# Reordering the first-layer input loads, and splitting the position DFT tiles into halves placed between the attention preparation steps

A Trainium2 kernel in raw Bass, reviewed for correctness before it was run.

## The reference

~~~python
import jax
import jax.numpy as jnp
from jax import lax
import numpy as np
D_MODEL = 1024
BATCH = 1
SEQ = 512
DEPTH = 2
GRID_W = 64
CTX_LEN = 256
EPS = 1e-6
F_GROUPS = 4
F_DIM = 64
F_WIDTH = F_GROUPS * F_DIM
MLA_HEADS = 6
MLA_Q_LORA = 192
MLA_KV_LORA = 128
MLA_NOPE = 64
MLA_ROPE = 32
MLA_V = 64
MLA_QK = MLA_NOPE + MLA_ROPE
MLA_WIDTH = MLA_HEADS * MLA_V
MLA_IN = MLA_Q_LORA + MLA_KV_LORA + MLA_ROPE
ROPE_BASE = 10000.0
Q_BLOCK = 128
GLA_HEADS = 4
GLA_DK = 48
GLA_DV = 96
GLA_GATE_RANK = 16
GLA_GATE_NORM = 16.0
GLA_CHUNK = 64
GLA_WIDTH = GLA_HEADS * GLA_DV
GLA_QK_W = GLA_HEADS * GLA_DK
GLA_IN = 2 * GLA_QK_W + 2 * GLA_WIDTH + GLA_GATE_RANK
MIX_WIDTH = F_WIDTH + MLA_WIDTH + GLA_WIDTH
IN_COLS = F_WIDTH + MLA_IN + GLA_IN
D_FF = 2816
CONV_W = 3
N_MOD = 6
kernel_name = "hybrid_fourier_mla_gla_dit_block"
def rms_norm(x, w):
    xf = x.astype(jnp.float32)
    y = xf * lax.rsqrt(jnp.mean(xf * xf, axis=-1, keepdims=True) + EPS)
    return y.astype(x.dtype) * w
def modulate(h, shift, scale):
    return h * (1 + scale) + shift
def adaln(cond, w_mod, b_mod):
    m = jax.nn.silu(cond) @ w_mod + b_mod
    return jnp.split(m, N_MOD, axis=-1)
def to_heads(t, n_heads, d):
    B, L, _ = t.shape
    return t.reshape(B, L, n_heads, d).transpose(0, 2, 1, 3)
def from_heads(t):
    B, H, L, d = t.shape
    return t.transpose(0, 2, 1, 3).reshape(B, L, H * d)
def axial_angles(n_tokens):
    rows = n_tokens // GRID_W
    row = jnp.repeat(jnp.arange(rows, dtype=jnp.float32), GRID_W)
    col = jnp.tile(jnp.arange(GRID_W, dtype=jnp.float32), rows)
    axis_dims = MLA_ROPE // 2
    inv_freq = jnp.power(ROPE_BASE, -jnp.arange(0, axis_dims, 2, dtype=jnp.float32) / axis_dims)
    return row[:, None] * inv_freq, col[:, None] * inv_freq
def rotate_half_pairs(t, ang):
    t1, t2 = jnp.split(t, 2, axis=-1)
    cos = jnp.cos(ang).astype(t.dtype)
    sin = jnp.sin(ang).astype(t.dtype)
    return jnp.concatenate([t1 * cos - t2 * sin, t1 * sin + t2 * cos], axis=-1)
def rope_part(t, ang_r, ang_c):
    t_nope, t_rope = t[..., :MLA_NOPE], t[..., MLA_NOPE:]
    t_r, t_c = jnp.split(t_rope, 2, axis=-1)
    return jnp.concatenate([t_nope, rotate_half_pairs(t_r, ang_r), rotate_half_pairs(t_c, ang_c)], axis=-1)
def fourier_mix(f):
    B, L, _ = f.shape
    fg = f.astype(jnp.float32).reshape(B, L, F_GROUPS, F_DIM)
    y = jnp.fft.fft2(fg, axes=(1, 3), norm="ortho").real
    return y.reshape(B, L, F_WIDTH).astype(f.dtype)
def mla_q(p, q_lora_norm_w, w_uq, q_norm_w, ang_r, ang_c):
    B, L, _ = p.shape
    c_q = p[..., :MLA_Q_LORA]
    q = (rms_norm(c_q, q_lora_norm_w) @ w_uq).reshape(B, L, MLA_HEADS, MLA_QK)
    q = rms_norm(q, q_norm_w).transpose(0, 2, 1, 3)
    if ang_r is not None:
        q = rope_part(q, ang_r, ang_c)
    return q
def mla_kv(p, kv_lora_norm_w, w_ukv, k_norm_w, ang_r, ang_c):
    B, L, _ = p.shape
    c_kv = p[..., MLA_Q_LORA:MLA_Q_LORA + MLA_KV_LORA]
    k_pe = p[..., MLA_Q_LORA + MLA_KV_LORA:]
    kv = (rms_norm(c_kv, kv_lora_norm_w) @ w_ukv).reshape(B, L, MLA_HEADS, MLA_NOPE + MLA_V)
    k_nope, v = kv[..., :MLA_NOPE], kv[..., MLA_NOPE:]
    k = jnp.concatenate([k_nope, jnp.broadcast_to(k_pe[:, :, None, :], (B, L, MLA_HEADS, MLA_ROPE))], axis=-1)
    k = rms_norm(k, k_norm_w).transpose(0, 2, 1, 3)
    if ang_r is not None:
        k = rope_part(k, ang_r, ang_c)
    return k, v.transpose(0, 2, 1, 3)
def blocked_attention(q, k, v):
    B, H, L, dk = q.shape
    nb = L // Q_BLOCK
    scale = MLA_QK ** -0.5
    qb = q.reshape(B, H, nb, Q_BLOCK, dk).transpose(2, 0, 1, 3, 4)
    def one_block(q_blk):
        s = jnp.einsum("bhqd,bhkd->bhqk", q_blk, k).astype(jnp.float32) * scale
        pr = jax.nn.softmax(s, axis=-1).astype(v.dtype)
        return jnp.einsum("bhqk,bhkv->bhqv", pr, v)
    ob = lax.map(one_block, qb)
    return ob.transpose(1, 2, 0, 3, 4).reshape(B, H, L, v.shape[-1])
def gla_chunked(q, k, v, g, s0):
    B, H, T, dk = q.shape
    dv = v.shape[-1]
    n = T // GLA_CHUNK
    f32 = jnp.float32
    qc = q.astype(f32).reshape(B, H, n, GLA_CHUNK, dk)
    kc = k.astype(f32).reshape(B, H, n, GLA_CHUNK, dk)
    vc = v.astype(f32).reshape(B, H, n, GLA_CHUNK, dv)
    b = jnp.cumsum(g.astype(f32).reshape(B, H, n, GLA_CHUNK, dk), axis=3)
    b_last = b[:, :, :, -1:, :]
    q_in = qc * jnp.exp(b)
    k_in = kc * jnp.exp(-b)
    k_out = kc * jnp.exp(b_last - b)
    mask = jnp.tril(jnp.ones((GLA_CHUNK, GLA_CHUNK), dtype=bool))
    a = jnp.where(mask, jnp.einsum("bhncd,bhnsd->bhncs", q_in, k_in), 0.0)
    o_intra = jnp.einsum("bhncs,bhnsv->bhncv", a, vc)
    u = jnp.einsum("bhnsd,bhnsv->bhndv", k_out, vc)
    decay = jnp.exp(b_last[:, :, :, 0, :])
    def step(s, inp):
        dec, inc = inp
        return dec[..., None] * s + inc, s
    s_fin, s_prev = lax.scan(step, s0.astype(f32), (jnp.moveaxis(decay, 2, 0), jnp.moveaxis(u, 2, 0)))
    s_prev = jnp.moveaxis(s_prev, 0, 2)
    o_inter = jnp.einsum("bhncd,bhndv->bhncv", q_in, s_prev)
    return (o_intra + o_inter).reshape(B, H, T, dv), s_fin
def gla_parts(p):
    q, k, v, gk_lr, g = jnp.split(p, [GLA_QK_W, 2 * GLA_QK_W, 2 * GLA_QK_W + GLA_WIDTH,
                                      2 * GLA_QK_W + GLA_WIDTH + GLA_GATE_RANK], axis=-1)
    return (to_heads(q, GLA_HEADS, GLA_DK) * (GLA_DK ** -0.5), to_heads(k, GLA_HEADS, GLA_DK),
            to_heads(v, GLA_HEADS, GLA_DV), gk_lr, g)
def gla_log_decay(gk_lr, w_gk, b_gk):
    g = jax.nn.log_sigmoid((gk_lr @ w_gk + b_gk).astype(jnp.float32)) / GLA_GATE_NORM
    return to_heads(g, GLA_HEADS, GLA_DK)
def gla_direction(parts_x, parts_c, w_gk, b_gk, reverse):
    flip = (lambda t: jnp.flip(t, axis=2)) if reverse else (lambda t: t)
    qx, kx, vx, lx, _ = parts_x
    qc, kc, vc, lc, _ = parts_c
    B = qx.shape[0]
    s0 = jnp.zeros((B, GLA_HEADS, GLA_DK, GLA_DV), jnp.float32)
    o_c, s_c = gla_chunked(flip(qc), flip(kc), flip(vc), flip(gla_log_decay(lc, w_gk, b_gk)), s0)
    o_x, _ = gla_chunked(flip(qx), flip(kx), flip(vx), flip(gla_log_decay(lx, w_gk, b_gk)), s_c)
    return flip(o_x), flip(o_c)
def gla_output(o, g, norm_w):
    B, H, T, dv = o.shape
    o = rms_norm(o.transpose(0, 2, 1, 3).astype(g.dtype), norm_w).reshape(B, T, H * dv)
    return o * jax.nn.silu(g)
def token_mixer(h_x, h_c, ang_r, ang_c, w_in, mla_q_lora_norm_w, mla_w_uq, mla_kv_lora_norm_w,
                mla_w_ukv, mla_q_norm_w, mla_k_norm_w, gla_w_gk_fwd, gla_b_gk_fwd, gla_w_gk_bwd,
                gla_b_gk_bwd, gla_norm_w, w_out, need_ctx_out):
    p_x = h_x @ w_in
    p_c = h_c @ w_in
    f_x, m_x, g_x = jnp.split(p_x, [F_WIDTH, F_WIDTH + MLA_IN], axis=-1)
    f_c, m_c, g_c = jnp.split(p_c, [F_WIDTH, F_WIDTH + MLA_IN], axis=-1)
    k_c, v_c = mla_kv(m_c, mla_kv_lora_norm_w, mla_w_ukv, mla_k_norm_w, None, None)
    k_x, v_x = mla_kv(m_x, mla_kv_lora_norm_w, mla_w_ukv, mla_k_norm_w, ang_r, ang_c)
    q_x = mla_q(m_x, mla_q_lora_norm_w, mla_w_uq, mla_q_norm_w, ang_r, ang_c)
    a_x = blocked_attention(q_x, jnp.concatenate([k_c, k_x], axis=2), jnp.concatenate([v_c, v_x], axis=2))
    parts_x, parts_c = gla_parts(g_x), gla_parts(g_c)
    ox_f, oc_f = gla_direction(parts_x, parts_c, gla_w_gk_fwd, gla_b_gk_fwd, False)
    ox_b, oc_b = gla_direction(parts_x, parts_c, gla_w_gk_bwd, gla_b_gk_bwd, True)
    lin_x = gla_output(ox_f + ox_b, parts_x[4], gla_norm_w)
    y_x = jnp.concatenate([fourier_mix(f_x), from_heads(a_x), lin_x], axis=-1) @ w_out
    if not need_ctx_out:
        return y_x, None
    q_c = mla_q(m_c, mla_q_lora_norm_w, mla_w_uq, mla_q_norm_w, None, None)
    a_c = blocked_attention(q_c, k_c, v_c)
    lin_c = gla_output(oc_f + oc_b, parts_c[4], gla_norm_w)
    y_c = jnp.concatenate([fourier_mix(f_c), from_heads(a_c), lin_c], axis=-1) @ w_out
    return y_x, y_c
def conv_ffn(h, w_12, conv_w, conv_b, w_down):
    u = h @ w_12
    up = jnp.pad(u, ((0, 0), (1, 1), (0, 0)))
    u = up[:, :-2] * conv_w[0] + up[:, 1:-1] * conv_w[1] + up[:, 2:] * conv_w[2] + conv_b
    a, b = jnp.split(u, 2, axis=-1)
    return (jax.nn.silu(a) * b) @ w_down
def setup_inputs(seed: int = 0) -> dict:
    key = jax.random.key(seed)
    keys = iter(jax.random.split(key, 32))
    def nrm(shape, scale):
        return jax.random.normal(next(keys), shape, jnp.float32) * scale
    def gain(shape):
        return 1.0 + 0.02 * jax.random.normal(next(keys), shape, jnp.float32)
    D = D_MODEL
    return {
        "x": nrm((BATCH, SEQ, D), 1.0),
        "c": nrm((BATCH, D), 1.0),
        "ctx": nrm((BATCH, CTX_LEN, D), 1.0),
        "c_ctx": nrm((D,), 1.0),
        "mod_w": nrm((DEPTH, D, N_MOD * D), D ** -0.5),
        "mod_b": nrm((DEPTH, N_MOD * D), 0.02),
        "norm1_w": gain((DEPTH, D)),
        "norm2_w": gain((DEPTH, D)),
        "w_in": nrm((DEPTH, D, IN_COLS), D ** -0.5),
        "mla_q_lora_norm_w": gain((DEPTH, MLA_Q_LORA)),
        "mla_w_uq": nrm((DEPTH, MLA_Q_LORA, MLA_HEADS * MLA_QK), MLA_Q_LORA ** -0.5),
        "mla_kv_lora_norm_w": gain((DEPTH, MLA_KV_LORA)),
        "mla_w_ukv": nrm((DEPTH, MLA_KV_LORA, MLA_HEADS * (MLA_NOPE + MLA_V)), MLA_KV_LORA ** -0.5),
        "mla_q_norm_w": gain((DEPTH, MLA_QK)),
        "mla_k_norm_w": gain((DEPTH, MLA_QK)),
        "gla_w_gk_fwd": nrm((DEPTH, GLA_GATE_RANK, GLA_QK_W), GLA_GATE_RANK ** -0.5),
        "gla_b_gk_fwd": nrm((DEPTH, GLA_QK_W), 0.02),
        "gla_w_gk_bwd": nrm((DEPTH, GLA_GATE_RANK, GLA_QK_W), GLA_GATE_RANK ** -0.5),
        "gla_b_gk_bwd": nrm((DEPTH, GLA_QK_W), 0.02),
        "gla_norm_w": gain((DEPTH, GLA_DV)),
        "w_out": nrm((DEPTH, MIX_WIDTH, D), MIX_WIDTH ** -0.5),
        "ffn_w_12": nrm((DEPTH, D, 2 * D_FF), D ** -0.5),
        "ffn_conv_w": nrm((DEPTH, CONV_W, 2 * D_FF), CONV_W ** -0.5),
        "ffn_conv_b": nrm((DEPTH, 2 * D_FF), 0.02),
        "ffn_w_down": nrm((DEPTH, D_FF, D), D_FF ** -0.5),
    }
def reference(x, c, ctx, c_ctx, mod_w, mod_b, norm1_w, norm2_w, w_in, mla_q_lora_norm_w, mla_w_uq,
              mla_kv_lora_norm_w, mla_w_ukv, mla_q_norm_w, mla_k_norm_w, gla_w_gk_fwd, gla_b_gk_fwd,
              gla_w_gk_bwd, gla_b_gk_bwd, gla_norm_w, w_out, ffn_w_12, ffn_conv_w, ffn_conv_b, ffn_w_down):
    ang_r, ang_c = axial_angles(x.shape[1])
    xc = ctx
    for l in range(DEPTH):
        last = l == DEPTH - 1
        sh1, sc1, g1, sh2, sc2, g2 = [m[:, None, :] for m in adaln(c, mod_w[l], mod_b[l])]
        csh1, csc1, cg1, csh2, csc2, cg2 = adaln(c_ctx, mod_w[l], mod_b[l])
        h_x = modulate(rms_norm(x, norm1_w[l]), sh1, sc1)
        h_c = modulate(rms_norm(xc, norm1_w[l]), csh1, csc1)
        y_x, y_c = token_mixer(h_x, h_c, ang_r, ang_c, w_in[l], mla_q_lora_norm_w[l], mla_w_uq[l],
                               mla_kv_lora_norm_w[l], mla_w_ukv[l], mla_q_norm_w[l], mla_k_norm_w[l],
                               gla_w_gk_fwd[l], gla_b_gk_fwd[l], gla_w_gk_bwd[l], gla_b_gk_bwd[l],
                               gla_norm_w[l], w_out[l], not last)
        x = x + g1 * y_x
        h_x = modulate(rms_norm(x, norm2_w[l]), sh2, sc2)
        x = x + g2 * conv_ffn(h_x, ffn_w_12[l], ffn_conv_w[l], ffn_conv_b[l], ffn_w_down[l])
        if not last:
            xc = xc + cg1 * y_c
            h_c = modulate(rms_norm(xc, norm2_w[l]), csh2, csc2)
            xc = xc + cg2 * conv_ffn(h_c, ffn_w_12[l], ffn_conv_w[l], ffn_conv_b[l], ffn_w_down[l])
    return x
_drawn_inputs = setup_inputs
def setup_inputs(seed=0):
    import zlib
    import numpy as np
    out = dict(_drawn_inputs(seed))
    spreads = {}
    factors = {'norm1_w': 3.37,
     'norm2_w': 2.924,
     'mla_q_lora_norm_w': 8.0,
     'mla_kv_lora_norm_w': 8.0,
     'mla_q_norm_w': 8.0,
     'mla_k_norm_w': 8.0,
     'gla_b_gk_fwd': 8.0,
     'gla_b_gk_bwd': 8.0,
     'gla_norm_w': 6.743,
     'ffn_conv_b': 3.486}
    for name, (base, spread) in spreads.items():
        noise = np.random.default_rng([zlib.crc32(name.encode()), seed]).standard_normal(out[name].shape)
        drawn = base * np.exp(spread * noise) if base else spread * noise
        out[name] = jnp.asarray(drawn.astype(out[name].dtype))
    for name, factor in factors.items():
        out[name] = (out[name] * factor).astype(out[name].dtype)
    return out
~~~

## The kernel before

This version passed the check below.

Parts that the change does not touch are left out, as marked.

~~~python
from contextlib import ExitStack
import concourse.bass as bass
import numpy as np
from concourse import mybir
F32 = mybir.dt.float32
F32R = mybir.dt.float32r
I32 = mybir.dt.int32
ALU = mybir.AluOpType
ACT = mybir.ActivationFunctionType
AX_X = mybir.AxisListType.X
DEPTH, D, NX, NC = 2, 1024, 512, 256
NT = NX + NC
P = 128
KD = D // P
EPS = 1e-6
F_DIM, F_WIDTH = 64, 256
HEADS, Q_LORA, KV_LORA, NOPE, ROPE, VDIM = 6, 192, 128, 64, 32, 64
QK = NOPE + ROPE
QH = Q_LORA // 2
GH, DK, DV, RANK, CHUNK = 4, 48, 96, 16, 64
GRID_W, ROPE_BASE, GATE_NORM = 64, 10000.0, 16.0
D_FF = 2816
NPAIR = D_FF // P
SCALE = QK ** -0.5
NCH = NT // CHUNK
EXP_LN_SET = 6
RING = 4
SPLIT = 2
PARTS = (8, 8, 6)
KOUT = 9
SLOT = KOUT * P
MCOLS = 512
MG = MCOLS // P
NBLK = 6 * D // MCOLS
BLK_A = 4
BLK_DIRECT = 2
BLK_B = NBLK - BLK_A
TILES_B = BLK_B * KD
INP_UNITS = 16
(U_CQ0, U_CQ1, U_CKV, U_K01, U_K23, U_V0, U_V1, U_V2,
 U_F0, U_F1, U_Q01, U_Q23, U_G0, U_G1, U_G2, U_G3) = range(INP_UNITS)
NSPLIT = INP_UNITS + KD + 2 * NPAIR + KD * len(PARTS)
def four_tiles(l):
    return 8 if l < DEPTH - 1 else 4
def _stream():
    order = []
    for l in range(DEPTH):
        for u in range(INP_UNITS):
            order.append(("inp", l, u))
            if l == 0:
                order += [("mod", 0, u * TILES_B // INP_UNITS + j) for j in range(TILES_B // INP_UNITS)]
        order += [("four", l, j) for j in range(four_tiles(l))]
        order += [("out", l, u) for u in range(KD)]
        for p, n in enumerate(PARTS):
            order += [("up", l, 2 * sum(PARTS[:p]) + i) for i in range(2 * n)]
            order += [("dn", l, p * KD + u) for u in range(KD)]
    return order
LOADS = _stream()
STREAM = [t for t in LOADS if t[0] != "mod"]
PART_OF = {t: g for g, t in enumerate(STREAM)}
SPLITS = [t for t in STREAM if t[0] != "four"]
SPLIT_NO = {t: n for n, t in enumerate(SPLITS)}
WHOLE_NO = {t: n for n, t in enumerate(t for t in STREAM if t[0] == "four")}
RAW_OF_SPLIT = [PART_OF[t] for t in SPLITS]
FINISH_AT = {(0, 0): (0, 1), (0, KD - 1): (2,), (1, 0): (3, 4, 5), (1, KD - 1): (6,), (2, 0): (7, 8, 9), (2, KD - 1): (10, 11)}
V_MODB, V_N1, V_N2, V_QL, V_KVL, V_QW, V_KW, V_GN, V_CONV = 0, 48, 56, 64, 66, 67, 68, 69, 70
NV = V_CONV + NPAIR * 8
def build_trunk(nc, x_t, c_t, vec, w_mod, w_inp, w_four_x, w_four_c, w_outp, w_up, w_dn0, w_dn1, w_dn2,
# ... lines 69 to 122 left out
    mfirst = [ar(f"mfirst{i}", [P, KD // 2, MCOLS], 8 * i) for i in range(2 * BLK_A)]
    msum_a = [[ar(f"msum_a{i}_{c}", [P, MCOLS], 64 + 4 * i + 2 * c) for c in range(2)] for i in range(BLK_A - BLK_DIRECT)]
    mtile_b = [ar(f"mtile_b{i}", [P, MCOLS], 111 + 2 * i) for i in range(3)]
    msum_b = [[ar(f"msum_b{i}_{c}", [P, MCOLS], 117 + 4 * i + 2 * c) for c in range(2)] for i in range(2)]
    mtile_c = [ar(f"mtile_c{i}", [P, MCOLS], 48 + 2 * i) for i in range(2)]
    msum_c = [ar(f"msum_c{i}", [P, MCOLS], o) for i, o in enumerate((52, 120, 122, 124))]
    mixfa = ar("mixfa", [P, 5, NT], 54)
    gdft = ar("gdft", [P, 6, 4 * P], 69)
# ... lines 131 to 145 left out
    kr = ar("kr", [P, NT], 75)
    qr = [ar(f"qr{i}", [P, NT], o) for i, o in enumerate((72, 108))]
    kin = [ar(f"kin{i}", [P, NT], o) for i, o in enumerate((78, 111))]
    ktok = [ar(f"ktok{i}", [P, 6, P], o) for i, o in enumerate((81, 114))]
    st = ar("st", [P, NCH, DV], 84)
    am = [ar(f"am{i}", [P, NT], 89 + 3 * i) for i in range(2)]
    osq = ar("osq", [P, NT], 95)
    ors = ar("ors", [P, NT], 98)
    ga = [ar(f"ga{i}", [P, 2 * NX], o) for i, o in enumerate((101, 117))]
    ot = ar("ot", [P, NT], 105)
    mhi = ar("mhi", [P, KOUT, NT], 69, F32R)
# ... lines 157 to 174 left out
    S_OUT = INP_UNITS
# ... lines 176 to 184 left out
        return 2 if nn and nn % 2 == 0 else 0
    KEY_TILES = (4, 5, 0, 1, 2, 3)
    KEY_BANK = (0, 2, 0, 2, 1, 3)
    def u_col(c):
        return (4 + 2 * (c % 2) + c // 2 // 3) * 512 + (c // 2 % 3) * DV
    with ExitStack() as ctx:
        ps = ctx.enter_context(nc.psum_tensor("ps", [P, 8 * 512], F32))
        def acc(s, a=0, b=NT, rows=(0, P)):
            return ps[rows[0]:rows[1], s * 1024 + a:s * 1024 + b]
        def bank(k, a=0, b=512, rows=(0, P)):
            return ps[rows[0]:rows[1], k * 512 + a:k * 512 + b]
        def sem(name):
            return ctx.enter_context(nc.semaphore(name))
        const_in, table_in, x_in, small_in, stored = (sem(n) for n in ("const_in", "table_in", "x_in", "small_in", "stored"))
        raw_in = [sem(f"raw_in{s}") for s in range(RING)]
        whole_used = sem("whole_used")
        hi_ready, lo_ready = sem("hi_ready"), sem("lo_ready")
        unit_done = sem("unit_done")
        pe_bar, act_bar, dve_bar = sem("pe_bar"), sem("act_bar"), sem("dve_bar")
        act_step, dve_step = sem("act_step"), sem("dve_step")
        mfirst_in = [sem(f"mfirst_in{i}") for i in range(2 * BLK_A)]
        mtile_b_in = [sem(f"mtile_b_in{i}") for i in range(3)]
        mtile_c_in = [sem(f"mtile_c_in{i}") for i in range(2)]
        msum_a_d, msum_b_d, mprod_b, msum_b_p = (sem(n) for n in ("msum_a_d", "msum_b_d", "mprod_b", "msum_b_p"))
        msum_c_p, blk_done, pool_step = sem("msum_c_p"), sem("blk_done"), sem("pool_step")
        ready0, csil_ready = sem("ready0"), sem("csil_ready")
        mod_ready = sem("mod_ready")
        sq_ready, sq_used, ssq_done = sem("sq_ready"), sem("sq_used"), sem("ssq_done")
        rstd_ready, xn_ready, ssum_ready, modn_ready = (sem(n) for n in ("rstd_ready", "xn_ready", "ssum_ready", "modn_ready"))
        hh_ready, h_ready = sem("hh_ready"), sem("h_ready")
        evac_a, evac_d = sem("evac_a"), sem("evac_d")
        vtr_done, vtr_a, vtr_d = sem("vtr_done"), sem("vtr_a"), sem("vtr_d")
        gd_done, gd_a, gd_d, four_done = sem("gd_done"), sem("gd_a"), sem("gd_d"), sem("four_done")
        lat_sq, lat_ssq, lat_rs, lat_n = sem("lat_sq"), sem("lat_ssq"), sem("lat_rs"), sem("lat_n")
        kpw_ready, kpe_rot, va_done, va_a, va_d = sem("kpw_ready"), sem("kpe_rot"), sem("va_done"), sem("va_a"), sem("va_d")
        q_raw, q_sq, q_ssq, rq_ready, qn_ready, q_rot = (sem(n) for n in ("q_raw", "q_sq", "q_ssq", "rq_ready", "qn_ready", "q_rot"))
        k_raw, k_sq, k_ssq, rk_ready, qk_ready = (sem(n) for n in ("k_raw", "k_sq", "k_ssq", "rk_ready", "qk_ready"))
        s_done, sc_done, mx_ready, diag_ready, row_done, row_ready = (sem(n) for n in ("s_done", "sc_done", "mx_ready", "diag_ready", "row_done", "row_ready"))
        st_done, p_exp, pv_done, o_out = sem("st_done"), sem("p_exp"), sem("pv_done"), sem("o_out")
        z_done, ls_ready, g_ready = sem("z_done"), sem("ls_ready"), sem("g_ready")
        b_done, e_ready, eo_raw, eo_ready, gq_ready, gk_ready = (sem(n) for n in ("b_done", "e_ready", "eo_raw", "eo_ready", "gq_ready", "gk_ready"))
        kt_done, ktok_ready, ud_done, st_ready, a_done, am_ready = (sem(n) for n in ("kt_done", "ktok_ready", "ud_done", "st_ready", "a_done", "am_ready"))
        go_done, osq_ready, ossq_done, ors_ready, lin_ready = (sem(n) for n in ("go_done", "osq_ready", "ossq_done", "ors_ready", "lin_ready"))
        rep_ready, kin_ready, zeroed = sem("rep_ready"), sem("kin_ready"), sem("zeroed")
        mhi_ready, mlo_ready, x_upd = sem("mhi_ready"), sem("mlo_ready"), sem("x_upd")
        center_ready, gate_ready, side_ready, silu_ready = (sem(n) for n in ("center_ready", "gate_ready", "side_ready", "silu_ready"))
        fh_ready, hidh_ready, hid_ready, kpe_sq = (sem(n) for n in ("fh_ready", "hidh_ready", "hid_ready", "kpe_sq"))
        NCONST, NTABLE, NZERO = 2, 6, 7
        class Chain:
            def __init__(self, eng, own):
                self.eng, self.own, self.n, self.off = eng, own, 0, None
            def step(self, ins):
                ins.then_inc(self.own, 1)
                self.n += 1
            def wait(self, back=0):
                n = self.n - back
                self.eng.wait_ge(self.own, n if self.off is None else self.off + n)
        block = ctx.enter_context(nc.Block())
        @block.sync
        def _(sp):
            sp.dma_start(craw[:].rearrange("p a b -> p (a b)"), c_t).then_inc(const_in, 16)
            sp.dma_start(par[:].rearrange("p a b -> p (a b)"), vec).then_inc(const_in, 16)
            def load_first(blk):
                for i in (2 * blk, 2 * blk + 1):
                    sp.dma_start(mfirst[i][:], w_mod[0, blk, :, i % 2 * (KD // 2):(i % 2 + 1) * (KD // 2), :]).then_inc(mfirst_in[i], 16)
            load_first(BLK_DIRECT)
            load_first(0)
            for i in range(2):
                k = slice(i * KD // 2, (i + 1) * KD // 2)
                sp.dma_start(xt[:, k, :], x_t[:, k, :]).then_inc(x_in, 16)
            load_first(BLK_DIRECT + 1)
            load_first(1)
            def source(what, l, i):
                if what == "inp":
                    return w_inp[l, i], KD * P
                if what == "four":
                    return (w_four_x[i], 4 * 2 * P) if i < 4 else (w_four_c[i - 4], 2 * 2 * CHUNK)
                if what == "out":
                    return w_outp[l, i], KOUT * P
                if what == "up":
                    return w_up[l, i], KD * P
                return w_dn[i // KD][l, i % KD], PARTS[i // KD] * P
            def load(g):
                if g >= RING:
                    before = STREAM[g - RING]
                    if before in WHOLE_NO:
                        sp.wait_ge(whole_used, WHOLE_NO[before] + 1)
                    else:
                        sp.wait_ge(lo_ready, SPLIT_NO[before] + 1)
                src, w = source(*STREAM[g])
                sp.dma_start(raw[g % RING][:, 0:w], src).then_inc(raw_in[g % RING], 16)
            def load_modulation(t):
                if t < 3:
                    sp.wait_ge(h_ready, KD)
                else:
                    sp.wait_ge(msum_b_d, t - 2)
                    sp.wait_ge(mprod_b, t - 2)
                sp.dma_start(mtile_b[t % 3][:], w_mod[0, BLK_A + t // KD, :, t % KD, :]).then_inc(mtile_b_in[t % 3], 16)
            g = 0
            for what, l, i in LOADS[:INP_UNITS + TILES_B]:
                while g < min(RING, INP_UNITS):
                    load(g)
                    g += 1
                if what == "mod":
                    load_modulation(i)
                elif g <= i + RING - 1 and g < INP_UNITS:
                    load(g)
                    g += 1
            while g < len(STREAM):
                what, l, i0 = STREAM[g]
                n = 0
                while g + n < len(STREAM) and STREAM[g + n] == (what, l, i0 + n) and what == "up" and \
                        STREAM[g + n - RING] == (what, l, i0 + n - RING):
                    n += 1
                rounds = n // RING
                if rounds < 2:
                    load(g)
                    g += 1
                    continue
                with sp.Fori(0, rounds) as it:
                    for s in range(RING):
                        sp.wait_ge(lo_ready, it * RING + (SPLIT_NO[STREAM[g + s - RING]] + 1))
                        sp.dma_start(raw[(g + s) % RING][:, 0:KD * P], w_up[l, it * RING + (i0 + s)]).then_inc(raw_in[(g + s) % RING], 16)
                g += rounds * RING
            sp.wait_ge(x_upd, DEPTH * KD * (1 + len(PARTS)))
            sp.dma_start(out, xt[:, :, 0:NX]).then_inc(stored, 16)
            sp.wait_ge(stored, 16)
        @block.gpsimd
        def _(pool):
            tt_ = nc.gpsimd.tensor_tensor
            pool.dma_start(ident[:], k_ident).then_inc(table_in, 16)
            pool.dma_start(tri[:].rearrange("p a b -> p (a b)"), k_tri).then_inc(table_in, 16)
            pool.dma_start(amask[:].rearrange("p a b -> p (a b)"), k_mask).then_inc(table_in, 16)
            pool.dma_start(rope[NOPE:QK, :, :].rearrange("p a b -> p (a b)"), k_rope).then_inc(table_in, 16)
            pool.dma_start(rot[NOPE:QK, :], k_rot).then_inc(table_in, 16)
            pool.dma_start(dftf[:], k_dft).then_inc(table_in, 16)
            def load_small(l):
                pool.dma_start(uq[:].rearrange("p a b -> p (a b)"), w_uq[l]).then_inc(small_in, 16)
                pool.dma_start(ukv[:], w_ukv[l]).then_inc(small_in, 16)
# ... lines 324 to 341 left out
            for l in range(1, DEPTH):
# ... lines 343 to 349 left out
                for t in range(NBLK * KD):
# ... lines 351 to 366 left out
                    for c in cs if k else ():
                        pool.wait_ge(pool_step, steps - (len(cs) - 1))
                        o = msum_c[sum_no(l, blk, c) % 4][:]
                        tt_(o, o, mprod[c][:], ALU.add).then_inc(pool_step, 1)
# ... lines 371 to 378 left out
        def _(pe):
# ... lines 380 to 386 left out
            def finish(sums, blk, bank_no):
                for g in range(MG):
                    for c, v in enumerate(sums):
                        o = bank_no * 512 + (blk * MG + g) * 2 + c
                        last = mm(ps[:, o:o + 1], v[:, g * P:(g + 1) * P], ones[:, 0:1], start=True, stop=True)
# ... lines 392 to 410 left out
            def product(s, slot, hi, lo, rows, n, arrives=None):
                for k in range(len(rows)):
                    if arrives:
                        pe.wait_ge(arrives[0], arrives[1] + k + 1)
                    ins = row_tile(s, slot, hi, lo, rows, n, k)
                ins.then_inc(unit_done, 1)
            def row_tile(s, slot, hi, lo, rows, n, k):
                r = rows[k]
                wh, wl = whi[slot][0:r, k * P:(k + 1) * P], wlo[slot][0:r, k * P:(k + 1) * P]
                for w, y in ((wh, hi), (wh, lo), (wl, hi)):
                    for a, b in chunks(n):
                        ins = mm(acc(s, a, b), w, y[0:r, k, a:b], start=(k == 0 and w is wh and y is hi),
                                 stop=(k == len(rows) - 1 and w is wl))
                return ins
            def first_two(arrived, count, hi, lo, rows, n):
                for k in range(len(rows)):
                    pe.wait_ge(arrived, count + k + 1)
                    for s in range(2):
                        ins = row_tile(s, s, hi, lo, rows, n, k)
                        if k == len(rows) - 1:
                            ins.then_inc(unit_done, 1)
            pe.wait_ge(const_in, 16 * NCONST)
            pe.wait_ge(ready0, 1)
            pe.wait_ge(csil_ready, 1)
            for l in range(DEPTH):
                n = width(l)
                if l:
                    pe.wait_ge(x_upd, l * KD * 4 - 2)
                else:
                    for blk in range(BLK_DIRECT, BLK_A):
                        direct(blk - BLK_DIRECT)
                        pe.wait_ge(msum_a_d, (blk - BLK_DIRECT + 1) * 2 * KD)
                        finish(msum_a[blk - BLK_DIRECT], blk, 7)
                sum_squares(2 * l, NT)
                pe.wait_ge(lo_ready, s_base(l) + 2)
                if l:
                    pe.wait_ge(x_upd, l * KD * 4)
                first_two(h_ready, 2 * l * KD, hhi, hlo, [P] * KD, NT)
                for u in range(2, INP_UNITS):
                    pe.wait_ge(lo_ready, s_base(l) + u + 1)
                    if u >= 3 and u % 2:
                        pe.wait_ge(evac_a, l * 10 + (u - 3) // 2 + 1)
                    elif u >= 3:
                        pe.wait_ge(evac_d, l * 6 + (u - 4) // 2 + 1 if u < 15 else l * 6 + 6)
                    product(u % 3, u % 2, hhi, hlo, [P] * KD, NT if u < U_F0 or l < DEPTH - 1 else NX)
                    blk = (u - 3) // 2
                    if l == 0 and u >= 3 and u % 2:
                        pe.wait_ge(msum_b_d, (blk + 1) * KD)
                        pe.wait_ge(msum_b_p, (blk + 1) * (KD - 1))
                        finish(msum_b[blk % 2], BLK_A + blk, 7)
                if l == 0:
                    pe.wait_ge(mod_ready, 2)
                    pe.wait_ge(table_in, 16 * NTABLE)
                barrier()
                for tt in range(6):
                    for j in range(3):
                        last = nc.tensor.transpose(bank(tt, j * P, (j + 1) * P), vt[:, j, tt * P:(tt + 1) * P], ident[:])
                    last.then_inc(vtr_done, 1)
                for tt in range(n // P):
                    if tt >= 2:
                        pe.wait_ge(gd_a if tt % 2 else gd_d, 3 * l + tt // 2)
                    for f in range(2):
                        last = mm(bank(6 + tt % 2, f * 2 * P, (f + 1) * 2 * P), ft[:, f, tt * P:(tt + 1) * P], dftf[:], start=True, stop=True)
                    last.then_inc(gd_done, 1)
                pe.wait_ge(vtr_d, 3 * l + 3)
                pe.wait_ge(vtr_a, 3 * l + 3)
                pe.wait_ge(gd_a, 3 * l + n // (2 * P))
                pe.wait_ge(gd_d, 3 * l + n // (2 * P))
                if l == 0:
                    pe.wait_ge(msum_b_d, TILES_B)
                    pe.wait_ge(msum_b_p, BLK_B * (KD - 1))
                    finish(msum_b[(BLK_B - 1) % 2], NBLK - 1, 5)
                def position_dft(blk):
                    g = PART_OF["four", l, blk]
                    pe.wait_ge(raw_in[g % RING], 16 * (g // RING + 1))
                    kt, w, first = (4, P, 0) if blk < 4 else (2, CHUNK, 4)
                    for f in range(2):
                        o = bank(f, blk * P, (blk + 1) * P) if blk < 4 else bank(2, f * NC + (blk - 4) * CHUNK, f * NC + (blk - 3) * CHUNK)
                        for k in range(kt):
                            for cs in range(2):
                                last = mm(o, gdft[:, first + k, f * 2 * P + cs * P:f * 2 * P + (cs + 1) * P],
                                          raw[g % RING][:, k * 2 * w + cs * w:k * 2 * w + (cs + 1) * w],
                                          start=(k == 0 and cs == 0), stop=(k == kt - 1 and cs == 1))
                    last.then_inc(whole_used, 1)
                def latent_squares():
                    pe.wait_ge(lat_sq, 3 * l + 2)
                    for a, b in chunks(NT):
                        mm(acc(3, a, b, (0, QH)), ones[0:QH, 0:QH], qsq[0][0:QH, a:b], start=True, stop=False)
                        last = mm(acc(3, a, b, (0, QH)), ones[0:QH, 0:QH], qsq[1][0:QH, a:b], start=False, stop=True)
                    last.then_inc(lat_ssq, 1)
                    if l == 0:
                        pe.wait_ge(mod_ready, 3)
                    pe.wait_ge(lat_sq, 3 * l + 3)
                    for a, b in chunks(NT):
                        last = mm(acc(2, a, b), ones[:], ksq[:, a:b], start=True, stop=True)
                    last.then_inc(lat_ssq, 1)
                def shared_key():
                    pe.wait_ge(kpw_ready, l + 1)
                    mm(bank(3, 0, NX, (NOPE, QK)), rot[NOPE:QK, :], kpe[NOPE:QK, 0:NX], start=True, stop=True).then_inc(kpe_rot, 1)
                def head_values():
                    pe.wait_ge(small_in, (l + 1) * 48)
                    pe.wait_ge(lat_n, 2 * l + 2)
                    for tt in range(6):
                        if tt >= 2:
                            pe.wait_ge(va_a if tt % 2 else va_d, 3 * l + tt // 2)
                        mm(bank(6 + tt % 2, 0, HEADS * VDIM), ckv[:, tt * P:(tt + 1) * P],
                           ukv[:, HEADS * NOPE:HEADS * (NOPE + VDIM)], start=True, stop=True).then_inc(va_done, 1)
                    pe.wait_ge(va_a, 3 * l + 3)
                    pe.wait_ge(va_d, 3 * l + 3)
                def prepare(h):
                    hh = l * HEADS + h
                    def query():
                        if h:
                            pe.wait_ge(qk_ready, hh)
                        for a, b in chunks(n):
                            for k in range(2):
                                last = mm(acc(3, a, b, (0, QK)), uq[:, k, h * QK:(h + 1) * QK], cq[:, k, a:b], start=(k == 0), stop=(k == 1))
                        last.then_inc(q_raw, 1)
                    def query_squares():
                        pe.wait_ge(q_sq, hh + 1)
                        for a, b in chunks(n):
                            last = mm(acc(3, a, b, (0, QK)), ones[0:QK, 0:QK], qsq[0][0:QK, a:b], start=True, stop=True)
                        last.then_inc(q_ssq, 1)
                    def key():
                        pe.wait_ge(rq_ready, hh + 1)
                        for a, b in chunks(NT):
                            last = mm(acc(3, a, b, (0, NOPE)), ukv[:, h * NOPE:(h + 1) * NOPE], ckv[:, a:b], start=True, stop=True)
                        last.then_inc(k_raw, 1)
                    def key_squares():
                        pe.wait_ge(k_sq, hh + 1)
                        for a, b in chunks(NT):
                            last = mm(acc(3, a, b, (0, QK)), ones[0:QK, 0:QK], ksq[0:QK, a:b], start=True, stop=True)
                        last.then_inc(k_ssq, 1)
                    def partner():
                        pe.wait_ge(rk_ready, hh + 1)
                        pe.wait_ge(qn_ready, hh + 1)
                        mm(acc(3, 0, NX, (NOPE, QK)), rot[NOPE:QK, :], qh[h % 2][NOPE:QK, 0:NX], start=True, stop=True).then_inc(q_rot, 1)
                    return query, query_squares, key, key_squares, partner
                pieces = [latent_squares, shared_key, head_values, *prepare(0)]
                for blk in range(four_tiles(l)):
                    position_dft(blk)
                    pieces.pop(0)()
                for piece in pieces:
                    piece()
                barrier()
                for h in range(HEADS):
                    hh = l * HEADS + h
                    q_, k_ = qh[h % 2], kh[h % 2]
                    following = iter(prepare(h + 1) if h + 1 < HEADS else ())
                    def next_piece():
                        piece = next(following, None)
                        if piece:
                            piece()
                    def scores(j, s):
                        for a, b in chunks(NT):
                            last = mm(acc(s, a, b), q_[0:QK, j * P:(j + 1) * P], k_[0:QK, a:b], start=True, stop=True)
                        last.then_inc(s_done, 1)
                    def shifted(i):
                        kt = KEY_TILES[i]
                        for a, b in chunks(n) if kt >= 4 else [(0, NX)]:
                            o = KEY_BANK[i] * 512
                            last = mm(ps[:, o + a:o + b], k_[:, kt * P:(kt + 1) * P], q_[:, a:b], start=True, stop=True)
                        last.then_inc(st_done, 1)
                    def values(i):
                        kt = KEY_TILES[i]
                        pe.wait_ge(p_exp, 6 * hh + i + 1)
                        v = vall[:, kt, h // 2, VDIM * (h % 2):VDIM * (h % 2) + P]
                        for a, b in chunks(n) if kt >= 4 else [(0, NX)]:
                            last = mm(acc(2, a, b), v, pt[:, kt, a:b], start=(i == 0), stop=(i == (5 if a == 0 else 1)))
                        if i == 5:
                            last.then_inc(pv_done, 1)
                    pe.wait_ge(qk_ready, hh + 1)
                    if h:
                        pe.wait_ge(p_exp, 6 * hh)
                    scores(0, 0)
                    scores(1, 1)
                    next_piece()
                    if h:
                        pe.wait_ge(o_out, hh)
                    scores(2, 2)
                    pe.wait_ge(mx_ready, 4 * hh + 1)
                    scores(3, 0)
                    if l < DEPTH - 1:
                        pe.wait_ge(mx_ready, 4 * hh + 2)
                        for j in range(2):
                            last = mm(acc(1, j * NC, (j + 1) * NC), q_[0:QK, NX + j * P:NX + (j + 1) * P], k_[0:QK, NX:NT], start=True, stop=True)
                        last.then_inc(sc_done, 1)
                    next_piece()
                    pe.wait_ge(diag_ready, hh + 1)
                    for a, b in chunks(n):
                        last = mm(acc(2, a, b), ones[:], diag[:].rearrange("p a b -> p (a b)")[:, a:b], start=True, stop=True)
                    last.then_inc(row_done, 1)
                    next_piece()
                    pe.wait_ge(row_ready, hh + 1)
                    shifted(0)
                    shifted(1)
                    next_piece()
                    pe.wait_ge(p_exp, 6 * hh + 1)
                    shifted(2)
                    values(0)
                    pe.wait_ge(p_exp, 6 * hh + 2)
                    shifted(3)
                    values(1)
                    next_piece()
                    shifted(4)
                    values(2)
                    shifted(5)
                    for i in range(3, 6):
                        values(i)
                for tt in range(6):
                    mm(bank(gate_bank(tt)), lr[0:RANK + 1, tt * P:(tt + 1) * P], wgk[:], start=True, stop=True).then_inc(z_done, 1)
# ... lines 622 to 689 left out
                pe.wait_ge(x_upd, l * KD * 4 + KD)
                for p, np_ in enumerate(PARTS):
                    s0, p0 = s_base(l) + s_up(p), pair_base(l, p)
                    xu = l * KD * 4 + (1 + p) * KD
# ... lines 694 to 701 left out
                    else:
                        up_pair(s0, lambda ab: pe.wait_ge(x_upd, xu - 1 + ab), 0)
                        if l < DEPTH - 1:
                            pe.wait_ge(modn_ready, l * len(PARTS) + p)
                    up_pair(s0, lambda ab: pe.wait_ge(x_upd, xu), 1)
                    with pe.Fori(1, np_ // 2) as it:
# ... lines 708 to 720 left out
                if l < DEPTH - 1:
                    pe.wait_ge(modn_ready, (l + 1) * len(PARTS))
        @block.scalar
        def _(act):
            A = nc.scalar.activation
# ... lines 726 to 780 left out
            for l in range(DEPTH):
# ... lines 782 to 835 left out
                def prepare(h):
# ... lines 837 to 851 left out
                    return query, query_rms, key, key_rms
                for piece in prepare(0):
                    piece()
                act.wait_ge(whole_used, WHOLE_NO["four", l, 3] + 1)
                copy(mixfa[:, 0, 0:NX], bank(0))
                barrier()
                for h in range(HEADS):
# ... lines 859 to 866 left out
                    if following:
                        for piece in following[:3]:
                            piece()
                    exp_of(0)
                    exp_of(1)
# ... lines 872 to 938 left out
                norm(l, 1, n)
                for p, np_ in enumerate(PARTS):
                    i0 = s_up(p) - S_OUT
                    p0 = pair_base(l, p)
# ... lines 943 to 964 left out
                    with act.Fori(1, np_ // 2) as it:
                        round_(it)
                    if p == len(PARTS) - 1 and l < DEPTH - 1:
                        exp_and_ln()
                    for u in range(KD):
                        i = i0 + 2 * np_ + u + 2
                        if u + 2 < KD:
                            high(n0 + i, np_ * P)
                        elif p < len(PARTS) - 1:
                            high(n0 + i, KD * P)
                        if p == len(PARTS) - 1 and l < DEPTH - 1:
                            square(2 * l + 2, u, NT)
        @block.vector
        def _(dve):
# ... lines 979 to 1022 left out
            def first_sum(blk, c):
                number = 2 * (blk - BLK_DIRECT) + c
                for k in range(KD):
                    if k % (KD // 2) == 0:
                        dve.wait_ge(mfirst_in[2 * blk + k // (KD // 2)], 16)
                    w, o = mfirst[2 * blk + k // (KD // 2)][:, k % (KD // 2), :], msum_a[blk - BLK_DIRECT][c][:]
                    if k == 0:
                        ts(o, w, csil[:, k, c:c + 1], None, ALU.mult).then_inc(msum_a_d, 1)
# ... lines 1031 to 1060 left out
            for c in range(2):
                first_sum(BLK_DIRECT, c)
            for c in range(2):
                first_sum(BLK_DIRECT + 1, c)
            dve.wait_ge(x_in, 32)
            for k in range(KD):
                add_square(0, k, NT)
            dve.wait_ge(blk_done, BLK_A)
            modulation(0, 0, 1, 7)
            modulation(0, 1, BLK_DIRECT, 6)
            me.step(modulation(0, BLK_DIRECT, BLK_A, 7))
            me.wait()
            norm_scale(0, 0).then_inc(mod_ready, 1)
            for l in range(DEPTH):
# ... lines 1075 to 1159 left out
                prepare(0)
                dve.wait_ge(whole_used, WHOLE_NO["four", l, 3] + 1)
                copy(mixfa[:, 1, 0:NX], bank(1))
                if l < DEPTH - 1:
                    dve.wait_ge(whole_used, WHOLE_NO["four", l, 7] + 1)
                    copy(mixfa[:, 0:2, NX:NT], bank(2).rearrange("p (f t) -> p f t", f=2))
                barrier()
# ... lines 1167 to 1270 left out
                norm(l, 1, n)
                for p, np_ in enumerate(PARTS):
                    i0 = s_up(p) - S_OUT
                    p0 = pair_base(l, p)
                    def round_(it):
                        q_at = p0 if it is None else it * 2 + p0
                        for s in range(2):
                            for ab, c in ((0, ca), (1, cb)):
# ... lines 1279 to 1290 left out
                                for a, b, _ in parts:
                                    me.wait(len(parts) - 1)
                                    ins = stt(c[s][:, a:b - 1], acc(i, a + 1, b), w2, c[s][:, a:b - 1], ALU.mult, ALU.add)
                                    if b == parts[-1][1]:
# ... lines 1295 to 1312 left out
                    for u in range(KD):
                        if u and p == len(PARTS) - 1 and l < DEPTH - 1:
                            add_square(2 * l + 2, u - 1, NT)
                        dve.wait_ge(unit_done, n0 + i0 + 2 * np_ + u + 1)
                        update(l, u, u % 3, 5, l * KD * 4 + (1 + p) * KD + u, n)
                        i = i0 + 2 * np_ + u + 2
                        if u + 2 < KD:
                            low(n0 + i, np_ * P)
                        elif p < len(PARTS) - 1:
                            low(n0 + i, KD * P)
                    if l < DEPTH - 1:
# ... lines 1324 to 1328 left out
                        last.then_inc(modn_ready, 1)
                        dve.wait_ge(modn_ready, l * len(PARTS) + p + 1)
                        if p == len(PARTS) - 1:
                            for which in range(2):
                                last = norm_scale(l + 1, which)
# ... lines 1334 to 1390 left out
def _layout(i):
# ... lines 1392 to 1404 left out
    gk = np.zeros((DEPTH, RANK + 1, GH, 2, 64), np.float32)
    for d, s in enumerate(("fwd", "bwd")):
        gk[:, :RANK, :, d, :DK] = i["gla_w_gk_" + s].reshape(DEPTH, RANK, GH, DK)
        gk[:, RANK, :, d, :DK] = i["gla_b_gk_" + s].reshape(DEPTH, GH, DK)
# ... lines 1409 to 1420 left out
    r = 0
    for p, n in enumerate(PARTS):
        out[f"w_dn{p}"] = _tiles(i["ffn_w_down"][:, r * P:(r + n) * P], cols)
        r += n
    return out | _constants()
_ORDER = ["x_t", "c_t", "vec", "w_mod", "w_inp", "w_four_x", "w_four_c", "w_outp", "w_up", "w_dn0", "w_dn1", "w_dn2",
          "w_uq", "w_ukv", "w_gk", "k_ident", "k_tri", "k_mask", "k_rope", "k_rot", "k_dft"]
def kernel(**inputs):
# ... lines 1429 to 1432 left out
    args = [nc.dram_tensor(f"in_{k}", arrays[k].shape, mybir.dt.from_np(arrays[k].dtype), kind="ExternalInput").ap() for k in _ORDER]
    args.append(nc.dram_tensor("out_t", (P, KD, NX), F32, kind="ExternalOutput").ap())
# ... lines 1435 to 1439 left out
~~~

## The change

The change lets the direct modulation blocks get all their weights before `xt` arrives, because the vector and tensor engines consume those weights first. It also interleaves the position DFT with attention preparation more finely. Each of the eight preparation pieces is issued first and is followed by one half (`f` = 0 or 1) of a DFT tile, so the tensor engine has work while the scalar and vector engines evacuate that piece. The four context tiles of layer 0 run after the last piece.

~~~diff
--- before.py
+++ after.py
@@ -248,13 +248,13 @@
                 for i in (2 * blk, 2 * blk + 1):
                     sp.dma_start(mfirst[i][:], w_mod[0, blk, :, i % 2 * (KD // 2):(i % 2 + 1) * (KD // 2), :]).then_inc(mfirst_in[i], 16)
             load_first(BLK_DIRECT)
             load_first(0)
+            load_first(BLK_DIRECT + 1)
+            load_first(1)
             for i in range(2):
                 k = slice(i * KD // 2, (i + 1) * KD // 2)
                 sp.dma_start(xt[:, k, :], x_t[:, k, :]).then_inc(x_in, 16)
-            load_first(BLK_DIRECT + 1)
-            load_first(1)
             def source(what, l, i):
                 if what == "inp":
                     return w_inp[l, i], KD * P
                 if what == "four":
@@ -479,20 +479,21 @@
                 if l == 0:
                     pe.wait_ge(msum_b_d, TILES_B)
                     pe.wait_ge(msum_b_p, BLK_B * (KD - 1))
                     finish(msum_b[(BLK_B - 1) % 2], NBLK - 1, 5)
-                def position_dft(blk):
+                def position_dft(blk, fs=(0, 1)):
                     g = PART_OF["four", l, blk]
                     pe.wait_ge(raw_in[g % RING], 16 * (g // RING + 1))
                     kt, w, first = (4, P, 0) if blk < 4 else (2, CHUNK, 4)
-                    for f in range(2):
+                    for f in fs:
                         o = bank(f, blk * P, (blk + 1) * P) if blk < 4 else bank(2, f * NC + (blk - 4) * CHUNK, f * NC + (blk - 3) * CHUNK)
                         for k in range(kt):
                             for cs in range(2):
                                 last = mm(o, gdft[:, first + k, f * 2 * P + cs * P:f * 2 * P + (cs + 1) * P],
                                           raw[g % RING][:, k * 2 * w + cs * w:k * 2 * w + (cs + 1) * w],
                                           start=(k == 0 and cs == 0), stop=(k == kt - 1 and cs == 1))
-                    last.then_inc(whole_used, 1)
+                    if 1 in fs:
+                        last.then_inc(whole_used, 1)
                 def latent_squares():
                     pe.wait_ge(lat_sq, 3 * l + 2)
                     for a, b in chunks(NT):
                         mm(acc(3, a, b, (0, QH)), ones[0:QH, 0:QH], qsq[0][0:QH, a:b], start=True, stop=False)
@@ -546,13 +547,13 @@
                         pe.wait_ge(qn_ready, hh + 1)
                         mm(acc(3, 0, NX, (NOPE, QK)), rot[NOPE:QK, :], qh[h % 2][NOPE:QK, 0:NX], start=True, stop=True).then_inc(q_rot, 1)
                     return query, query_squares, key, key_squares, partner
                 pieces = [latent_squares, shared_key, head_values, *prepare(0)]
-                for blk in range(four_tiles(l)):
+                for i, piece in enumerate(pieces):
+                    piece()
+                    position_dft(i // 2, (i % 2,))
+                for blk in range(len(pieces) // 2, four_tiles(l)):
                     position_dft(blk)
-                    pieces.pop(0)()
-                for piece in pieces:
-                    piece()
                 barrier()
                 for h in range(HEADS):
                     hh = l * HEADS + h
                     q_, k_ = qh[h % 2], kh[h % 2]
~~~

## The check

The check is the build for the chip, then a run in the instruction-level simulator with its race detector on. The run must end, and the outputs must be finite and agree with the reference within bounds. The ways it can end:

A. it passes
B. a data race: two accesses to the same memory (SBUF, PSUM or DRAM) that nothing orders, a PSUM bank conflict among them
C. a semaphore race: a wait that different increments can meet, or an increment or clear that is not ordered with a wait and can change what the wait sees
D. deadlock or hang: instructions wait on each other for ever, whether the build finds the cycle, the simulator stops, or the run times out
E. NaN or inf turns up in an output or on the way
F. wrong values: finite, but they differ from the reference by more than the check allows
G. a read of memory that was never written or still holds another tile's data, or an access out of bounds
H. the build refuses the kernel: no space, an operand or instruction that the hardware rules do not allow, or a check of the builder such as low-precision accumulation
I. the chip stops the program with an error

## The review, before the run

**Load order.** The sync engine issues eight `mfirst` DMAs and two `xt` DMAs with no wait between them, so a reorder cannot block the queue.
- Each `mfirst` half has its own semaphore, `mfirst_in[i]`, and its target does not change.
- Both `xt` halves increment `x_in`. The vector engine waits for the full 32 before `add_square`, after both direct `first_sum` pairs.
- No visible reader of `xt` takes its order from a weight load.

**Trip count.** `pieces` holds 3 + 5 = 8 entries.
- `position_dft(i // 2, (i % 2,))` gives tiles 0 to 3, `f` = 0 then 1, each once.
- The trailing loop is `range(4, 8)` in layer 0 and `range(4, 4)` in layer 1. That matches `four_tiles(l)`, so no tile is skipped or doubled.

**`whole_used`.** The increment sits under `if 1 in fs`, so there is one per tile, in ascending tile order. Layer 0 gives 8 and layer 1 gives 4, which agrees with `WHOLE_NO`. The `f` = 0 matmuls precede it on the same in-order engine, as before. A raw slot is therefore not refilled between the two halves, and the repeated `raw_in` wait meets the same value.

**Deadlock.** This needs the closest trace.
- Four tiles 0 to 3 of layer 0 are g = 16 to 19. Their loads wait only for `lo_ready` of input units 12 to 15.
- Tile 4 (g = 20) waits for `whole_used` 1, which follows `shared_key`. Tile 7 waits for 4, which follows `partner`. All four are consumed after the pieces.
- The scalar and vector engines run `prepare(0)` before waiting for `WHOLE_NO["four", l, 3] + 1`, so no piece waits on a tile that follows it.
- `latent_squares` now precedes tile 0. Its waits are `lat_sq` and, in layer 0, `mod_ready` 3. Their visible inputs are complete by then: `finish(..., NBLK - 1, 5)` is already issued.
- A hidden early split of out unit 0 would be a risk, because g = 24 now waits for tile 4 after `partner`. The old order released tile 4 after `query`. Nothing visible puts that split before the barrier.

**PSUM.** `acc(s)` covers banks 2s and 2s+1.
- Tiles 0 to 3 write banks 0 and 1, and tiles 4 to 7 write bank 2.
- The pieces use banks 4 to 7, plus bank 3 for `shared_key`, so they are disjoint from the tiles.
- Before this phase the tensor engine waits for `vtr_a`, `vtr_d`, `gd_a` and `gd_d`. Bank 5 from `finish` is guarded by `mod_ready` 3 inside `latent_squares`.
- The scalar copy of bank 0 and the vector copy of bank 1 start at `whole_used` 4 (12 in layer 1), after the last write there. Tiles 4 to 7 write bank 2 meanwhile, and its copy waits for tile 7.
- Heads reuse banks 0 to 3 only after `barrier()`.

**Accumulation.** As the Trainium skill's page "PSUM — Partial Sum Buffer" states, a starting matmul clears the written bits of its whole bank and quadrants. Each (`blk`, `f`) group still runs from start to stop without another group in its bank. Pieces run only between complete groups, so no partial sum is lost.

**Lifetime of `gdft`.** This deserves the least trust. Rows 0 to 3 (offsets 69 to 77) were last read before `query`; now they are read until after `partner`.
- The visible aliases written after `gdft`, `qr[0]`, `kr`, `kin[0]` and `mhi`, belong to GLA and the output projection, after the barrier.
- The buffers first written after `query` are probably only `qh[0]` and `kh[0]`, whose offsets are hidden. `shifted` reads all 97 partitions of them while QK is 96, so they need a prepared row beyond QK. That makes sharing with `gdft` unlikely.
- `cq`, `ckv` and `vall` are written before the old tile 3 read, so an alias there would have failed the check already.

**Python and numerics.** `i` and `piece` were already locals of the tensor function, and `last` is assigned in every call. Operands, shapes and arithmetic order within each output are unchanged.

Chances: A 0.90, B 0.04, C 0.01, D 0.03, E 0.003, F 0.007, G 0.004, H 0.004, I 0.002.

Forecast: A.

## The result

The version passed the check.

## Which parts matter

Each of these was run through the same check:

- the change without its part at lines 252 to 252 (from `for i in range(2):`) of the kernel before: deadlocked ("DeadlockException: Deadlock detected! / simulate(): machine quiescent with 22 timeline(s) still parked — deadlock: /   core 0 I-11785: parked on SemWait { wait: SyncWait { sync_type: semaphore, id: 124, ant_name: Some("mfirst_in6"), wait_mode: sem_ge_imm, wait_value: Some(16), wait_reg: None }, receive_overhead_ns: 7 }")
- the change without its part at lines 255 to 256 (from `load_first(BLK_DIRECT + 1)`) of the kernel before: failed with a data race ("RaceCondition: Single-core race (core 0) / WRITE(mfirst6_104) without proper synchronization with prior op WRITE(mfirst6_104) that updates mfirst_in6 to 16, but this WRITE only waited on mfirst_in6 >= 0. Both are SDMA packets (numbered per (queue, engine) ring, over the whole run, in the order their producers registered them): prior is packets on HWDGE queue of SP (qSPDynamicHW) engines 0,1,2,3,4,5,6,7,8,9,10,11,12,13,14,15 (#6 on engine 0); current is packets on HWDGE queue of SP (qSPDynamicHW) engines 0,1,2,3,4,5,6,7,8,9,10,11,12,13,14,15 (#12 on engin")
- the change without its part at lines 494 to 494 (from `last.then_inc(whole_used, 1)`) of the kernel before: failed with a data race ("RaceCondition: Single-core race (core 0) / READ(raw0_50) without proper synchronization with prior op WRITE(raw0_50) that updates raw_in0 to 96, but this READ only waited on raw_in0 >= 80. The prior op is SDMA packets on HWDGE queue of SP (qSPDynamicHW) engines 0,1,2,3,4,5,6,7,8,9,10,11,12,13,14,15 (#96 on engine 0). / Prior Instruction I-409 :  SP DMACopy wait:S[whole_used]>=1 out=[dt.float32@raw0_50_set:[[1152, 128], [1, 256]]] in=[dt.float32@in_w_four_c_set:[[256, 128], [1, 256]]] queue=qSPDynamicHW mode=Copy oob_is_err=True cce_op=AluOpType.bypass si")

## Why

**One release per DFT tile.** `position_dft` now runs twice for each of tiles 0 to 3, and both halves read the same slot `raw[g % RING]`. The increment stands under `if 1 in fs:`, so only the second half releases the slot.
- The run with the unconditional `last.then_inc(whole_used, 1)` left in place shows why this decides. It failed with a data race on `raw0_50`.
- The numbers identify the tiles. Layer 0's tile 0 is g = 16: slot 0, with a wait of 16 * (4 + 1) = 80. Tile 4 is g = 20: slot 0, bringing `raw_in0` to 96.
- The message names exactly these: a write that updates `raw_in0` to 96, and a read that waited only on 80. The write is the `in_w_four_c` copy, which waits for `S[whole_used]>=1`.
- So the `f` = 0 half raised `whole_used` to 1, the sync engine refilled slot 0, and the `f` = 1 half still had to read tile 0 there.
- With the condition, the release hangs on the last matmul of `f` = 1. Matmuls complete in program order, so the `f` = 0 reads are finished too.

**Totals of `whole_used`.** There are eight pieces, and `i // 2` with `i % 2` visits tiles 0 to 3 twice each, so they give four increments. `range(len(pieces) // 2, four_tiles(l))` adds four in layer 0 and none in layer 1. This matches `WHOLE_NO`, on which the sync engine's loads and the copies of banks 0, 1 and 2 wait.

**Each early weight loaded once.** `load_first(BLK_DIRECT + 1)` and `load_first(1)` are moved, and both ends of the move are needed.
- Without the insertion, nothing loads block 3, whose halves are `mfirst` 6 and 7. The vector engine's `first_sum(BLK_DIRECT + 1, c)` waits at `k == 0` on `mfirst_in[6]` for 16, and no later DMA in the sync program raises it. The run stopped on exactly that semaphore and value, although the message does not say which engine issued `I-11785`.
- Without the deletion, block 3 is loaded twice. Two writes of `mfirst6_104` are then ordered by nothing, and the second waited only on `mfirst_in6 >= 0`. Counting the sync engine's DMAs from 0, `mfirst[6]` is number 6 in its new place and 12 in its old one, which agrees with the message.

**`xt` arriving later.** The vector engine's reads of `xt` are all behind `dve.wait_ge(x_in, 32)`, the full count of both halves. Moving these DMAs may change when those reads start but cannot let them start before both halves have landed.

**Pieces against tiles.** `latent_squares` now comes before tile 0. In code order the scalar and vector engines finish `prepare(0)` before they wait for `WHOLE_NO["four", l, 3] + 1`, so no visible piece needs a later tile. The waits inside the left-out lines are covered only by the run having ended.

**PSUM.** Tiles 0 to 3 use banks 0 and 1, and tiles 4 to 7 use bank 2. The pieces use bank 3 and `acc(2)` and `acc(3)`, which are banks 4 to 7. Each (`blk`, `f`) group runs from `start` to `stop` inside one call, so a piece never falls within an open group.

**Not settled.** Rows 0 to 3 of `gdft`, and in layer 0 also rows 4 and 5, are now read until after `partner`, and some of the arena's aliases are left out. That the version passed the whole check is the evidence that none of them is written too soon. The load move alone, the DFT split alone, and any gain in time were not run.

## On a chip

The Trainium skill's DMA page says that only a semaphore's full count shows that all the data has landed. The waits shown on `mfirst_in`, `x_in` and `raw_in` are for full counts, so at those waits the new order should not depend on DMA timing. Whether either move saves time on a chip rests on nothing shown.

## The review in hindsight

The forecast was right. The deciding step was the count of `whole_used`: "A raw slot is therefore not refilled between the two halves". The run with the unconditional increment kept failed in just that way, on slot 0 with 96 against 80. The review gave the load positions g = 16 to 19 and g = 20, of which the message confirms 16 and 20.

It checked the load move only as a reorder. It did not say that each `mfirst` half must be issued exactly once, which the two other runs show to be a condition that matters there, though its count of eight `mfirst` DMAs implies it.

One small gap is in the `gdft` paragraph, which gives a longer lifetime to rows 0 to 3 alone. With 256 columns to an offset unit, as the spacing of the arena's tensors suggests, those rows occupy offsets 69 to 76, where `qr[0]`, `kr` and `mhi` overlap them. `kin[0]` at 78 overlaps rows 4 and 5, and in layer 0 their last read moved too: tile 7 ran before `partner` and now runs after it. The argument about `qh[0]` and `kh[0]` was a likelihood and not a proof, and the review gave that place the least trust.

## What to carry to other kernels

When one consumer of a buffer is split into parts, check that the release comes after every part has finished reading it. Then check that no earlier part can meet the refill's wait: one early increment was enough for the next load to overwrite a slot still being read. When a load is moved, check that it is issued exactly once. A missing copy left a waiter parked for ever, and a second copy raced with the first.
